# A change to a kernel

A Trainium2 kernel in raw Bass. Each change is traced through the code before it is run; then its result is given, and at the end why.

## The inputs

From the reference program:

~~~python
D_MODEL = 1024
BATCH = 1
SEQ = 256
DEPTH = 2
N_A_LAYERS = DEPTH // 2
N_B_LAYERS = DEPTH - N_A_LAYERS
N_DENSE = (DEPTH + 1) // 2
N_MOE = DEPTH // 2
RMS_EPS = 1e-6
A_HEADS = 4
A_INNER = D_MODEL
A_HEAD_DIM = A_INNER // A_HEADS
A_CONV = 4
A_CHUNK = 64
B_HEADS = 16
B_HEAD_DIM = D_MODEL // B_HEADS
B_KV_GROUPS = 4
B_REP = B_HEADS // B_KV_GROUPS
CMP_LEN = 32
CMP_STRIDE = 16
CMP_HIDDEN = 256
SEL_BLOCK = 64
SEL_TOPN = 16
WINDOW = 512
NSA_Q_BLOCK = 32
FORCED_SCORE = 1e4
FFN_DENSE = 2816
N_EXPERTS = 8
TOP_K = 2
FFN_EXPERT = 3584
FFN_TOKEN_BLOCK = 128
kernel_name = "yoco_mlstm_nsa_moe_block"
_drawn_inputs = setup_inputs
def setup_inputs(seed: int = 0) -> dict:
    key = jax.random.key(seed)
    ks = jax.random.split(key, 24)
    f32 = jnp.float32
    def nrm(k, shape, s):
        return jax.random.normal(k, shape, f32) * s
    D = D_MODEL
    HD = B_HEADS * B_HEAD_DIM
    GD = B_KV_GROUPS * B_HEAD_DIM
    i_bias = nrm(ks[4], (N_A_LAYERS, A_HEADS), 0.1)
    f_bias = jnp.linspace(3.0, 6.0, A_HEADS, dtype=f32)[None, :] + nrm(ks[5], (N_A_LAYERS, A_HEADS), 0.1)
    return {
        "x": nrm(ks[0], (BATCH, SEQ, D), 1.0),
        "norm_mix": 1.0 + nrm(ks[1], (DEPTH, D), 0.02),
        "norm_ffn": 1.0 + nrm(ks[2], (DEPTH, D), 0.02),
        "a_w_in": nrm(ks[3], (N_A_LAYERS, D, 4 * A_INNER + 2 * A_HEADS), D ** -0.5),
        "a_b_gate": jnp.concatenate([i_bias, f_bias], axis=-1),
        "a_conv": nrm(ks[6], (N_A_LAYERS, A_CONV, 2 * A_INNER), A_CONV ** -0.5),
        "a_norm_h": 1.0 + nrm(ks[7], (N_A_LAYERS, A_INNER), 0.02),
        "a_w_out": nrm(ks[8], (N_A_LAYERS, A_INNER, D), A_INNER ** -0.5),
        "norm_kv": 1.0 + nrm(ks[9], (D,), 0.02),
        "b_w_kv": nrm(ks[10], (D, 6 * GD), D ** -0.5),
        "b_cmp_pos": nrm(ks[11], (CMP_LEN, 2, B_HEAD_DIM), 0.02),
        "b_cmp_w1": nrm(ks[12], (2, CMP_LEN * B_HEAD_DIM, CMP_HIDDEN), (CMP_LEN * B_HEAD_DIM) ** -0.5),
        "b_cmp_w2": nrm(ks[13], (2, CMP_HIDDEN, B_HEAD_DIM), CMP_HIDDEN ** -0.5),
        "b_w_q": nrm(ks[14], (N_B_LAYERS, D, HD + 3 * B_HEADS), D ** -0.5),
        "b_b_gate": nrm(ks[15], (N_B_LAYERS, 3 * B_HEADS), 0.02),
        "b_w_out": nrm(ks[16], (N_B_LAYERS, HD, D), HD ** -0.5),
        "f_w_gu": nrm(ks[17], (N_DENSE, D, 2 * FFN_DENSE), D ** -0.5),
        "f_w_down": nrm(ks[18], (N_DENSE, FFN_DENSE, D), FFN_DENSE ** -0.5),
        "m_router": nrm(ks[19], (N_MOE, D, N_EXPERTS), D ** -0.5),
        "m_w_gu": nrm(ks[20], (N_MOE, N_EXPERTS, D, 2 * FFN_EXPERT), D ** -0.5),
        "m_w_down": nrm(ks[21], (N_MOE, N_EXPERTS, FFN_EXPERT, D), FFN_EXPERT ** -0.5),
        "norm_final": 1.0 + nrm(ks[22], (D,), 0.02),
    }
def setup_inputs(seed=0):
    import zlib
    import numpy as np
    out = dict(_drawn_inputs(seed))
    spreads = {}
    factors = {'norm_kv': 2.724, 'b_cmp_pos': 3.321, 'b_b_gate': 5.025, 'norm_final': 2.824}
    for name, (base, spread) in spreads.items():
        noise = np.random.default_rng([zlib.crc32(name.encode()), seed]).standard_normal(out[name].shape)
        drawn = base * np.exp(spread * noise) if base else spread * noise
        out[name] = __import__('jax').numpy.asarray(drawn.astype(out[name].dtype))
    for name, factor in factors.items():
        out[name] = (out[name] * factor).astype(out[name].dtype)
    return out
~~~

## The kernel

This version passes the check below. Parts that the changes do not touch are left out, as marked.

~~~python
import concourse.bass as bass
from concourse import mybir
from contextlib import ExitStack
P = 128
D, T = 1024, 256
NT, KD = T // P, D // P
HA, DA = 4, 256
HB, DB, G, R = 16, 64, 4, 4
NC_, CL, CS = 15, 32, 16
CH = 256
# ... lines 11 to 27 stand in the diff
C_BG = C_BIF + 2
C_POS = C_BG + 48
# ... lines 30 to 33 left out
def trunk(nc, x, packed, wts, moe, norm_ffn1, norm_final, out):
    F32, FR, I32 = mybir.dt.float32, mybir.dt.float32r, mybir.dt.int32
    ALU, ACT, AX = mybir.AluOpType, mybir.ActivationFunctionType, mybir.AxisListType
# ... lines 37 to 39 left out
    def sb(name, shape, dt=F32, at=None):
        size = 4
        for n in shape[1:]:
            size *= n
        if at is None:
# ... lines 45 to 53 stand in the diff
    ht_lo, _ = sb("ht_lo", [P, KD, T], FR)
    at_hi, a0 = sb("at_hi", [P, 22 * T], FR)
    at_lo, _ = sb("at_lo", [P, 22 * T], FR)
    arena_end = edge[0]
    sg, sg_at = sb("sg", [P, NT, 512])
    av, _ = sb("av", [P, NT, 512])
    pk, pk_at = sb("pk", [P, C_END])
    ws_hi, _ = sb("ws_hi", [P, KD, WS], FR)
    ws_lo, _ = sb("ws_lo", [P, KD, WS], FR)
    ident, _ = sb("ident", [P, P])
    tri_mask, tri_at = sb("tri_mask", [P, T])
    small, small_at = sb("small", [P, 512])
    sel_oh, _ = sb("sel_oh", [P, NT, P], FR)
    slot_iota, _ = sb("slot_iota", [P, P])
    rows, _ = sb("rows", [4, 8, T], F32, sg_at)
    o = a0
    qk, _ = sb("qk", [P, 16, T], F32, o); o += 16 * T * 4
    va, _ = sb("va", [P, NT, HA, DA + 1], F32, o); o += NT * HA * (DA + 1) * 4
    og, _ = sb("og", [P, NT, D], F32, o); o += NT * D * 4
    wd, _ = sb("wd", [P, HA, 384], F32, o); o += HA * 384 * 4
    pd, _ = sb("pd", [P, 2, 384], F32, o); o += 2 * 384 * 4
    nsel, _ = sb("nsel", [4, HA, P], F32, o); o += HA * P * 4
    assert o <= arena_end
    o = a0
    kt, _ = sb("kt", [P, 2, G, T], F32, o); o += 2 * G * T * 4
    vv, _ = sb("vv", [P, NT, 2, G * DB], F32, o); o += NT * 2 * G * DB * 4
    qt, _ = sb("qt", [P, 8, T], F32, o); o += 8 * T * 4
    ct_at = o
    ct, _ = sb("ct", [P, 2, G, T], F32, o); o += 2 * G * T * 4
    xf_at = o
    xf, _ = sb("xf", [P, XW], F32, o); o += (XW * 4 + 31) // 32 * 32
    hidt, _ = sb("hidt", [P, 2, 2, G * NC_], F32, o); o += 4 * G * NC_ * 4
    vbd, _ = sb("vbd", [P, G, R * DB], F32, o); o += G * R * DB * 4
    kc, _ = sb("kc", [P, G * NC_], F32, o); o += 64 * 4
    dat, _ = sb("dat", [P, NT, T], F32, o); o += NT * T * 4
    att, _ = sb("att", [P, 2, 2, 32], F32, o); o += 128 * 4
    gat, _ = sb("gat", [P, NT, 48], F32, o); o += 96 * 4
    coef, _ = sb("coef", [P, 2, 32], F32, o); o += 64 * 4
    assert o <= arena_end, (o, arena_end)
    xc_hi, _ = sb("xc_hi", [P, XW], FR, ct_at)
    xc_lo, _ = sb("xc_lo", [P, XW], FR, sg_at)
    hid, _ = sb("hid", [G * NC_, 2, CH], F32, small_at)
    sc, _ = sb("sc", [P, SC, 512], F32, xf_at)
    ptg = [sb("pt_even", [P, 4, R, P], F32, sg_at)[0], sb("pt_odd", [P, 4, R, P], F32, ct_at)[0]]
    pc, _ = sb("pc", [P, HB, 32], F32, small_at)
    hg_hi, _ = sb("hg_hi", [P, NT, D], FR, a0 + 28 * P * 4)
    hg_lo, _ = sb("hg_lo", [P, NT, D], FR, a0 + 22 * T * 4 + 28 * P * 4)
    pct, _ = sb("pct", [P, NT, 512], F32, xn_at)
    rows_g, _ = sb("rows_g", [P, D], F32, xn_at)
    y_hi, _ = sb("y_hi", [P, D], FR, xn_at)
    y_lo, _ = sb("y_lo", [P, D], FR, xn_at + D * 4)
    g1b, _ = sb("g1b", [P, D], F32, sg_at)
    gfb, _ = sb("gfb", [P, D], F32, ht_at)
    dcb, dcb_at = sb("dcb", [P, NT, HB, NC_])
    cval, _ = sb("cval", [P, NT, NC_])
    ones, _ = sb("ones", [P, P])
    tri1, _ = sb("tri1", [P, P])
    tri8, _ = sb("tri8", [P, NE, NE])
    selt, _ = sb("selt", [P, 2 * P], FR)
    gcol, _ = sb("gcol", [P, 1])
    iot, _ = sb("iot", [P, NE])
    tab, _ = sb("tab", [1, 32], I32)
    posj, _ = sb("posj", [P, NT, COLS])
    gatej, _ = sb("gatej", [P, NT, COLS])
    consts, _ = sb("consts", [P, 4])
    stats, _ = sb("stats", [P, 64])
    cmx, _ = sb("cmx", [P, 2, HB])
    big8, _ = sb("big8", [P, 2, NT * NE * NE], F32, dcb_at)
    rt, _ = sb("rt", [P, 16, NT * NE])
    picks, _ = sb("picks", [P, 12, NE], F32, dcb_at)
    pwork, _ = sb("pwork", [P, NT, 8, NE], F32, dcb_at + 12 * NE * 4)
    sgt, _ = sb("sgt", [P, 2, 4 * CAP_B], F32, pk_at)
    avt, _ = sb("avt", [P, 2, 4 * CAP_B], F32, pk_at + 8 * CAP_B * 4)
    fold, _ = sb("fold", [P, CAP_B], F32, tri_at)
    assert edge[0] <= nc.sbuf_usable_end, edge[0]
    B = [ctx.enter_context(nc.psum_tensor(f"bank{i}", [P, 512], F32)) for i in range(8)]
# ... lines 130 to 132 left out
    s_hi, s_lo, s_used, s_hh = sem("hi_ready"), sem("lo_ready"), sem("slot_used"), sem("half_hi_ready")
# ... lines 134 to 141 left out
    s_y, s_xu = sem("y_ready"), sem("x_updated")
# ... lines 143 to 159 left out
    s_cs, s_cb, s_ce, s_cp = sem("cmp_scores"), sem("cmp_biased"), sem("cmp_exp"), sem("cmp_probs")
    s_ct, s_ctc = sem("cmp_transposed"), sem("cmp_t_copied")
# ... lines 162 to 164 left out
    s_aoh, s_aol = sem("att_out_hi"), sem("att_out_lo")
    s_hgx, s_hgh, s_hgl = sem("gained"), sem("gained_hi"), sem("gained_lo")
    s_lg, s_le, s_lex = sem("logits"), sem("logits_shifted"), sem("logits_exp")
    s_selm, s_rank, s_tab = sem("chosen"), sem("ranked"), sem("jobs_ready")
# ... lines 169 to 174 left out
    QK0, V0, O0, WO0 = 0, 8, 12, 16
    FF0, DN0, KV0, W10, Q0, BO0, N0 = 20, 42, 53, 59, 63, 67, 71
# ... lines 177 to 184 stand in the diff
        if t == 0:
            engine.wait_ge(sem_, c + 1)
        else:
            engine.wait_ge(s_used, n + 1)
    def at_job(i, k, per, plus):
        return i * (2 * per) + (k * per + plus)
    block = ctx.enter_context(nc.Block())
    @block.sync
# ... lines 193 to 199 stand in the diff
        sp.dma_start(pk[:], packed).then_inc(s_pk, 16)
# ... lines 201 to 204 left out
        sp.wait_ge(s_tab, 1)
# ... lines 206 to 229 left out
        def step(ins):
            n[0] += 1
            ins.then_inc(s_pc, 1)
            pool.wait_ge(s_pc, n[0])
        step(g.memset(ident[:], 0.0))
        step(g.affine_select(out=ident[:], in_=ident[:], compare_op=ALU.not_equal, fill=1.0, base=0,
                             pattern=[[-1, P]], channel_multiplier=1))
# ... lines 237 to 241 left out
        step(g.affine_select(out=nsel[:], in_=nsel[:], compare_op=ALU.not_equal, fill=-1.0, base=0,
                             pattern=[[-1, HA], [0, P]], channel_multiplier=1))
        step(g.memset(tri_mask[:], 0.0))
        step(g.affine_select(out=tri_mask[:, 0:P], in_=tri_mask[:, 0:P], compare_op=ALU.is_ge, fill=NEG,
                             base=0, pattern=[[1, P]], channel_multiplier=-1))
# ... lines 247 to 270 left out
        step(g.affine_select(out=tri1[:], in_=tri1[:], compare_op=ALU.is_gt, fill=0.0, base=0,
                             pattern=[[1, P]], channel_multiplier=-1))
        step(g.memset(tri8[:], 1.0))
        step(g.affine_select(out=tri8[:], in_=tri8[:], compare_op=ALU.is_gt, fill=0.0, base=0,
                             pattern=[[1, NE], [-1, NE]], channel_multiplier=0))
# ... lines 276 to 287 left out
        for first in (0, CAP_B):
# ... lines 289 to 297 left out
    def _(act):
# ... lines 299 to 308 left out
        def split_half(n, second):
            if not second:
                act.wait_ge(landed[n % RAW], 16 * (n // RAW + 1))
                act.wait_ge(s_used, n - SPLIT + 1)
            w = slice(1024 * second, 1024 * second + 1024)
            a(w_hi[:, n % SPLIT, w], raw[:, n % RAW, w], ACT.Copy).then_inc(s_hi if second else s_hh, 1)
            if second:
                done[0] += 1
# ... lines 317 to 448 left out
        for i in range(4):
# ... lines 450 to 453 left out
            if i == 1:
                act.wait_ge(s_sf, 1)
                a(sc[0:WS, 2, 0:T], B[2][0:WS, 0:T], ACT.Copy).then_inc(s_sfc, 1)
# ... lines 457 to 460 left out
        def cmp_exp(t):
            act.wait_ge(s_cb, t + 1)
# ... lines 463 to 477 stand in the diff
                act.wait_ge(s_av, grp - 1)
# ... lines 479 to 485 stand in the diff
                  B[4 + grp % 2][0:64, :].rearrange("p (k o q) -> p o k q", k=2, o=2)[:, odd, :, :],
# ... lines 487 to 507 stand in the diff
        group_high(2 * G - 1)
# ... lines 509 to 524 left out
        def gathered_high(n, width=P):
            for h in range(2):
                act.wait_ge(s_gt, n + h + 1)
                a(ht_hi[:, 2 * h:2 * h + 2, :].rearrange("p k (o t) -> p (k o) t", o=2)[:, :, 0:width],
                  B[4 + h][:, :].rearrange("p (k t) -> p k t", k=4)[:, :, 0:width], ACT.Copy).then_inc(s_gah, 1)
        gathered_rows(0)
        gathered_high(0)
        def job(i, kind):
            nxt = [TURN]
            def split(m):
                while nxt[0] <= m:
# ... lines 536 to 542 stand in the diff
            def job_high(c):
                act.wait_ge(s_tp, at_job(i, kind, 7, 11 + c + 1))
                a(at_hi[:, 4 * c * P:(4 * c + 4) * P], B[4 + c % 2][:, :], ACT.Copy).then_inc(s_tph, 1)
            def silu_t(c):
                act.wait_ge(s_tp, at_job(i, kind, 7, 11 + c + 1))
                a(sgt[:, c % 2, :], B[4 + c % 2][:, 0:4 * CAP_B], ACT.Silu).then_inc(s_sgt, 1)
# ... lines 549 to 558 left out
            if kind == 0:
# ... lines 560 to 567 left out
                split(28 + AHEAD)
                job_high(6)
# ... lines 570 to 591 stand in the diff
            gathered_high(at_job(i, kind, 2, 2), P if kind else CAP_B)
            split(JOB_SLOTS - 1 + AHEAD)
# ... lines 594 to 611 left out
    def _(dve):
        v = nc.vector
        done, ch = [0], [0]
        def split_to(m):
# ... lines 616 to 628 stand in the diff
        def step(ins):
            ch[0] += 1
            ins.then_inc(s_dc, 1)
            dve.wait_ge(s_dc, ch[0])
# ... lines 633 to 644 left out
        def residual(stage, banks, last_slot):
            for n, b in enumerate(banks):
                t, half = divmod(n, 2)
# ... lines 648 to 766 left out
        def token_blocks():
            for c in range(2):
# ... lines 769 to 771 left out
                for g in range(G):
                    src = ct[:, c, g, :]
                    blocks = bass.AP(src.tensor, src.offset, [list(src.ap[0]), [2, 16], [CS, NC_]])
# ... lines 775 to 811 left out
        def cmp_bias(t):
            dve.wait_ge(s_cs, 2 * t + 2)
# ... lines 814 to 839 stand in the diff
                dve.wait_ge(s_at, n - SC + 1)
            dst = sc[:, n % SC, 0:2 * lk].rearrange("p (b k) -> p b k", b=2)
            step(v.scalar_tensor_tensor(
                dst, dat[:, t, 0:lk].rearrange("p (o k) -> p o k", o=1).broadcast_to([P, 2, lk]),
                float(2.0 ** (-8.0 * (h + 1) / HB)), B[n % 3][:, 0:2 * lk].rearrange("p (b k) -> p b k", b=2),
# ... lines 845 to 851 stand in the diff
            v.tensor_tensor(coef[:, :, n:n + 1], coef[:, :, n:n + 1],
                            gat[:, t, 3 * h + 1:3 * h + 3].rearrange("p (b o) -> p b o", o=1), ALU.mult).then_inc(s_cf, 1)
            dve.wait_ge(s_cf, n + 1)
# ... lines 855 to 861 stand in the diff
                v.tensor_tensor(ht_lo[dst], B[4 + grp % 2][0:64, :].rearrange("p (k o q) -> p o k q", k=2, o=2)[:, odd, :, :],
                                ht_hi[dst].bitcast(F32), ALU.subtract).then_inc(s_aol, 1)
        dve.wait_ge(s_const, 4)
# ... lines 865 to 884 stand in the diff
        split_to(N0 - 2 + AHEAD)
# ... lines 886 to 893 left out
        def one_hot(j, cap=P):
# ... lines 895 to 901 left out
        L = r[0]
# ... lines 903 to 906 left out
        for t in range(NT):
            mine = L[:, t, :].rearrange("p (e o) -> p e o", o=1).broadcast_to([P, NE, NE])
            other = L[:, t, :].rearrange("p (o e) -> p o e", o=1).broadcast_to([P, NE, NE])
# ... lines 910 to 922 left out
        cnt = r[7][:, 0, :]
# ... lines 924 to 929 left out
        step(v.tensor_tensor(rf[2], rf[2], rf[5], ALU.mult))
        step(v.tensor_reduce(r[4][:, :, 1], r[2], AX.X, ALU.add))
# ... lines 932 to 999 stand in the diff
                v.tensor_tensor(ht_lo[:, 2 * h:2 * h + 2, :].rearrange("p k t -> p (k t)"), B[4 + h][:, :],
                                ht_hi[:, 2 * h:2 * h + 2, :].rearrange("p k t -> p (k t)").bitcast(F32),
                                ALU.subtract).then_inc(s_gal, 1)
        def gathered_low_b(n):
            for h in range(2):
                dve.wait_ge(s_gah, n + h + 1)
                both = ht_hi[:, 2 * h:2 * h + 2, :].rearrange("p k (o t) -> p (k o) t", o=2)
                v.tensor_tensor(both[:, :, CAP_B:P], B[4 + h][:, :].rearrange("p (k t) -> p k t", k=4)[:, :, CAP_B:P],
                                both[:, :, 0:CAP_B].bitcast(F32), ALU.subtract).then_inc(s_gal, 1)
        gathered_low(0)
        split_to(N0 - 1 + TURN)
        def job(i, kind):
            nxt = [TURN]
            def split(m):
# ... lines 1014 to 1021 stand in the diff
                dst = slice(4 * c * P, (4 * c + 4) * P)
                v.tensor_tensor(at_lo[:, dst], B[4 + c % 2][:, :], at_hi[:, dst].bitcast(F32), ALU.subtract).then_inc(s_tpl, 1)
# ... lines 1024 to 1030 left out
            def low_b(c):
# ... lines 1032 to 1034 left out
                v.tensor_tensor(both[:, :, CAP_B:P], avt[:, c % 2, :].rearrange("p (k t) -> p k t", k=4),
                                both[:, :, 0:CAP_B].bitcast(F32), ALU.subtract).then_inc(s_tpl, 1)
            if kind == 0:
                for c in range(7):
# ... lines 1039 to 1060 stand in the diff
            else:
                one_hot(bass.ds(i * 2 + (kind + 1), 1), P if kind else CAP_B)
# ... lines 1063 to 1066 left out
                gathered_low_b(at_job(i, kind, 2, 2))
# ... lines 1068 to 1074 stand in the diff
            split(JOB_SLOTS - 2 + AHEAD)
            dve.wait_ge(s_gc, at_job(i, kind, 1, 1))
            for h in range(2):
# ... lines 1078 to 1091 stand in the diff
        pairs = dve.value_load(tab[0:1, 0:1], min_val=PAIRS, max_val=PAIRS_MAX)
        with dve.Fori(1, pairs) as i:
# ... lines 1094 to 1101 left out
    def _(pe):
        mm = nc.tensor.matmul
        def mm3(out_, sh, sl, mh, ml, first, last):
            mm(out_, sh, mh, start=first, stop=False)
            mm(out_, sh, ml, start=False, stop=False)
            return mm(out_, sl, mh, start=False, stop=last)
# ... lines 1108 to 1124 left out
        def features(n, bank, fresh=None):
# ... lines 1126 to 1134 left out
        def wide(n, b, banks, kt0, nkt, first, last, sem_, hi=hth, lo=htl, fresh=None):
# ... lines 1136 to 1145 left out
        def down(n, banks, kt0, first, last, hi=hth, lo=htl, fresh=None):
# ... lines 1147 to 1158 left out
        def small_features(bank, fresh=None):
# ... lines 1160 to 1320 left out
        for i in range(1, 4):
# ... lines 1322 to 1326 left out
            if i == 2:
                pe.wait_ge(s_sfc, 1)
                small_tokens(B[2], sc[0:WS, 2, 0:T]).then_inc(s_ng, 1)
        pe.wait_ge(s_kc, 5)
        def cmp_scores(t, odd, pairs):
            for pair in pairs:
# ... lines 1333 to 1339 stand in the diff
                if odd == 0:
                    pe.wait_ge(s_cs, 2 * t + 1)
        def cmp_transpose(t):
            pe.wait_ge(s_cp, t + 1)
            for g in range(G):
                ins = nc.tensor.transpose(B[7][:, g * P:(g + 1) * P],
# ... lines 1346 to 1352 stand in the diff
                pe.wait_ge(s_ab, n - 2)
# ... lines 1354 to 1360 stand in the diff
                pe.wait_ge(s_atc, n - 1)
            for b in range(blocks):
# ... lines 1363 to 1373 stand in the diff
            if j < 2 * (t + 1):
# ... lines 1375 to 1387 left out
        for n in range(2 * HB):
            if n + 3 < 2 * HB:
                head_scores(n + 3)
            if n > R:
# ... lines 1392 to 1405 stand in the diff
                    group_part(2 * G - 1, j)
# ... lines 1407 to 1438 left out
        def gu(s, bank, i, kind):
            n = N0 + s
            pe.wait_ge(s_lo, at_job(i, kind, JOB_SLOTS, n + 1))
            half = s % 2
            for k in range(4):
                kk = 4 * half + k
# ... lines 1445 to 1454 stand in the diff
        gather(2)
# ... lines 1456 to 1462 left out
        def job(i, kind):
# ... lines 1464 to 1470 left out
            def folded_t(c):
# ... lines 1472 to 1475 left out
                for half, src in enumerate((sg, av)):
                    for j in range(4):
                        to = (4 * half + j) * CAP_B
                        ins = mm(B[4 + c % 2][:, to:to + CAP_B], src[:, c % 2, j * P:(j + 1) * P], fold[:],
# ... lines 1480 to 1485 stand in the diff
                    if kind:
# ... lines 1487 to 1492 left out
                else:
# ... lines 1494 to 1501 stand in the diff
                        job_t(6)
# ... lines 1503 to 1519 left out
                pe.wait_ge(s_lo, at_job(i, kind, JOB_SLOTS, n + 1))
                pe.wait_ge(s_tpl, at_job(i, kind, 7, 11 + d // 2 + 1))
                for half in range(2):
                    for k in range(2):
                        kk = 2 * d + k
                        w = slice(half * 512, half * 512 + 512)
# ... lines 1526 to 1534 stand in the diff
                ins.then_inc(s_used, 1)
# ... lines 1536 to 1540 left out
            for n, b in enumerate((1, 7, 5, 2)):
                t, half = divmod(n, 2)
# ... lines 1543 to 1601 left out
    for n, part in enumerate(parts):
# ... lines 1603 to 1605 left out
        for n, part in enumerate(gated(kp(f["m_w_gu"][0, e]), kp(f["m_w_down"][0, e]), FE)):
# ... lines 1607 to 1616 left out
~~~

## The check

Each version is built for the chip and then run in the instruction-level simulator with its race detector on. The run must end, and the outputs must be finite and agree with the reference within bounds. A version can fail by a data race, a semaphore race, a deadlock, NaN or inf, wrong values, a read of memory that it has not written, or a refusal by the build. The simulator fills memory that was never written with NaN and refuses most reads of bytes that still belong to an earlier tile. The race detector takes semaphore waits and drains, with what follows from them, as order. Queue order serves between TensorE's matmuls and transposes, except in the row-tile case below; on another engine it does not order a compute instruction's write after an earlier compute instruction's read, whatever the distance. It also counts as data races, when nothing orders them, two engines on one PSUM bank and 32-partition quadrant, reads included; two matmuls from different row tiles of one tiling mode into one bank and quadrant; and two Pool instructions in which different Q7 cores both read or both write the same 16 partitions, the cores being counted from each operand's start partition. A wait on an engine's compute instruction covers its earlier compute instructions. Most reads of SBUF or PSUM bytes last written under another tensor's name are refused, padding included.

## Change 1, to the kernel above

~~~diff
--- before.py
+++ after.py
@@ -11,17 +11,19 @@
 FD, NE, FE = 2816, 8, 3584
 EPS = 1e-6
 NEG = -1e30
+ORDER = [(t, g) for half in (0, 2) for t in (1, 0) for g in (half, half + 1)]
+FIRST_T = ORDER[0][0]
 SLOT = 2048
-RAW, SPLIT = 7, 3
+RAW, SPLIT = 7, 4
 JOB_SLOTS = 7 * 4 + 14
 PAIRS, PAIRS_MAX = NE // 2, NE // 2 + 4
 CAP_B = 64
 COLS = 2 * PAIRS_MAX + 2
 XW = 2 * 16 * G * NC_ + 12
 XM = G * NC_ + 12
-AHEAD = 2
+AHEAD = 3
 SC = 4
-TURN = 3
+TURN = 4
 C_GAIN = 0
 C_CONV = C_GAIN + 56
 C_BIF = C_CONV + 64
@@ -45,9 +47,9 @@
             at = edge[0]
             edge[0] = (at + size + 31) // 32 * 32
         return nc.alloc_sbuf_tensor_at(name, list(shape), dt, offset=at), at
-    raw, _ = sb("raw", [P, RAW, SLOT])
+    raw, raw_at = sb("raw", [P, RAW, SLOT])
     w_hi, _ = sb("w_hi", [P, SPLIT, SLOT], FR)
-    w_lo, _ = sb("w_lo", [P, SPLIT, SLOT], FR)
+    w_lo, _ = sb("w_lo", [P, RAW, SLOT], FR, raw_at)
     xs, _ = sb("xs", [P, NT, D])
     xn, xn_at = sb("xn", [P, NT, D])
     ht_hi, ht_at = sb("ht_hi", [P, KD, T], FR)
@@ -177,8 +179,13 @@
     def job_slot(e, s):
         return moe[e, s, :, :].rearrange("e p n -> p (e n)")
     def weights(buf, n, b):
-        ring = {id(raw): RAW}.get(id(buf), SPLIT)
+        ring = {id(raw): RAW, id(w_lo): RAW}.get(id(buf), SPLIT)
         return buf[:, n % ring, :].rearrange("p (a b) -> p a b", b=b)
+    def head(n):
+        t, g = ORDER[n // R]
+        return t, R * g + n % R
+    def cmp_tile(i):
+        return FIRST_T if i == 0 else 1 - FIRST_T
     def num_banks(h):
         return (B[4], B[5]) if h == HA - 1 else (B[6], B[7])
     def tile_ready(engine, sem_, c, t, n):
@@ -193,7 +200,7 @@
     def _(sp):
         def load(n, src, base=0, off=0):
             if base or n >= RAW:
-                sp.wait_ge(s_lo, off + n - RAW + 1)
+                sp.wait_ge(s_used, off + n - RAW + 1)
             sp.dma_start(raw[:, n % RAW, :], src).then_inc(landed[n % RAW], 16)
         sp.dma_start(xs[:, 0, :], x[0, 0:P, :]).then_inc(s_x[0], 16)
         sp.dma_start(xs[:, 1, :], x[0, P:T, :]).then_inc(s_x[1], 16)
@@ -463,15 +470,15 @@
             a(pc[:, :, 0:NC_], pc[:, :, 0:NC_], ACT.Exp).then_inc(s_ce, 1)
         def cmp_t(t):
             act.wait_ge(s_ct, t + 1)
-            a(pct[:, t, :], B[7][:, :], ACT.Copy).then_inc(s_ctc, 1)
+            a(pct[:, cmp_tile(t), :], B[7][:, :], ACT.Copy).then_inc(s_ctc, 1)
         def head_exp(n):
-            lk = P * (n // HB + 1)
+            lk = P * (head(n)[0] + 1)
             act.wait_ge(s_ab, n + 1)
             for b in range(2):
                 v = sc[:, n % SC, b * lk:(b + 1) * lk]
                 a(v, v, ACT.Exp, bias=att[:, 0, b, n:n + 1], accum_out=att[:, 1, b, n:n + 1]).then_inc(s_ae, 1)
         def head_t(n):
-            blocks = 2 * (n // HB + 1)
+            blocks = 2 * (head(n)[0] + 1)
             act.wait_ge(s_at, n + 1)
             grp = n // R
             if grp >= 2:
@@ -479,7 +486,7 @@
             a(ptg[grp % 2][:, 0:blocks, n % R, :], B[(3, 6)[n % 2]][:, 0:blocks * P].rearrange("p (b q) -> p b q", b=blocks),
               ACT.Copy).then_inc(s_atc, 1)
         def group_high(grp):
-            t, g = divmod(grp, G)
+            t, g = ORDER[grp]
             act.wait_ge(s_av, grp + 1)
             for odd in range(2):
                 a(ht_hi[64 * odd:64 * odd + 64, 2 * g:2 * g + 2, t * P:(t + 1) * P],
@@ -487,21 +494,21 @@
                   ACT.Copy).then_inc(s_aoh, 1)
         head_exp(0)
         for n in range(2 * HB):
-            first = sc[:, n % SC, 0:P * (n // HB + 1)]
+            first = sc[:, n % SC, 0:P * (head(n)[0] + 1)]
             act.wait_ge(s_cf, n + 1)
             a(first, first, ACT.Copy, scale=coef[:, 0, n:n + 1]).then_inc(s_sca, 1)
             if n + 1 < 2 * HB:
                 head_exp(n + 1)
-            if n in (2, 14):
-                cmp_exp(n // 14)
+            if n in (2, 8):
+                cmp_exp(n // 8)
             if n:
                 head_t(n - 1)
-            if n in (4, 18):
-                cmp_t(n // 18)
+            if n in (4, 12):
+                cmp_t(n // 12)
             if n > 2 * R and n % R == 1:
                 group_high(n // R - 2)
             if n in (24, 26):
-                split_half(BO0 + 2, n == 26)
+                split_half(BO0 + 3, n == 26)
         head_t(2 * HB - 1)
         group_high(2 * G - 2)
         split_to(BO0 + 3)
@@ -536,7 +543,7 @@
                     n = N0 + nxt[0]
                     act.wait_ge(landed[n % RAW], at_job(i, kind, 16 * JOB_SLOTS // RAW, 16 * (n // RAW + 1)))
                     act.wait_ge(s_used, at_job(i, kind, JOB_SLOTS, n - SPLIT + 1))
-                    a(w_hi[:, n % SPLIT, :], raw[:, n % RAW, :], ACT.Copy).then_inc(s_hi, 1)
+                    a(w_hi[:, (n + kind * JOB_SLOTS) % SPLIT, :], raw[:, n % RAW, :], ACT.Copy).then_inc(s_hi, 1)
                     nxt[0] += 1
             def used(s):
                 act.wait_ge(s_used, at_job(i, kind, JOB_SLOTS, N0 + s + 1))
@@ -570,22 +577,22 @@
                 split(28 + 2 + AHEAD)
             else:
                 for c in range(7):
-                    split(4 * c + 3)
+                    split(4 * c + 4)
                     if c:
                         silu_t(c - 1)
                     used(4 * c + 1)
                     if c >= 2:
                         act.wait_ge(s_tp, at_job(i, kind, 7, 11 + c - 1))
                     a(sg[:, c % 2, :], B[0][:, :], ACT.Copy).then_inc(s_silu, 1)
-                    split(4 * c + 4)
+                    split(4 * c + 5)
                     if c:
                         high_b(c - 1)
-                    split(4 * c + 5)
+                    split(4 * c + 6)
                     used(4 * c + 3)
                     a(av[:, c % 2, :], B[1][:, :], ACT.Copy).then_inc(s_mul, 1)
-                split(28 + 3)
+                split(28 + 4)
                 silu_t(6)
-                split(28 + 4)
+                split(28 + 5)
                 high_b(6)
             gathered_rows(at_job(i, kind, 2, 2))
             split(28 + 4 + AHEAD)
@@ -616,13 +623,13 @@
             while done[0] <= min(m, N0 - 1 + TURN):
                 n = done[0]
                 dve.wait_ge(s_hi, n + 1)
-                v.tensor_tensor(w_lo[:, n % SPLIT, :], raw[:, n % RAW, :], w_hi[:, n % SPLIT, :].bitcast(F32),
+                v.tensor_tensor(w_lo[:, n % RAW, :], raw[:, n % RAW, :], w_hi[:, n % SPLIT, :].bitcast(F32),
                                 ALU.subtract).then_inc(s_lo, 1)
                 done[0] += 1
         def split_half(n, second):
             dve.wait_ge(s_hi if second else s_hh, n + 1 if second else 1)
             w = slice(1024 * second, 1024 * second + 1024)
-            ins = v.tensor_tensor(w_lo[:, n % SPLIT, w], raw[:, n % RAW, w], w_hi[:, n % SPLIT, w].bitcast(F32), ALU.subtract)
+            ins = v.tensor_tensor(w_lo[:, n % RAW, w], raw[:, n % RAW, w], w_hi[:, n % SPLIT, w].bitcast(F32), ALU.subtract)
             if second:
                 ins.then_inc(s_lo, 1)
                 done[0] += 1
@@ -814,26 +821,26 @@
             if t:
                 dve.wait_ge(s_ct, t)
             p = pc[:, :, 0:NC_]
-            step(v.tensor_tensor(p, B[7][:, :].rearrange("p (h n) -> p h n", n=32)[:, :, 0:NC_], dcb[:, t, :, :], ALU.add))
+            step(v.tensor_tensor(p, B[7][:, :].rearrange("p (h n) -> p h n", n=32)[:, :, 0:NC_], dcb[:, cmp_tile(t), :, :], ALU.add))
             step(v.tensor_reduce(cmx[:, 0, :], p, AX.X, ALU.max))
             v.tensor_tensor(p, p, cmx[:, 0, :].rearrange("p (h o) -> p h o", o=1).broadcast_to([P, HB, NC_]),
                             ALU.subtract).then_inc(s_cb, 1)
         def cmp_sums(t):
             dve.wait_ge(s_ce, t + 1)
             p = pc[:, :, 0:NC_]
-            step(v.tensor_tensor(p, p, cval[:, t, :].rearrange("p (o n) -> p o n", o=1).broadcast_to([P, HB, NC_]),
+            step(v.tensor_tensor(p, p, cval[:, cmp_tile(t), :].rearrange("p (o n) -> p o n", o=1).broadcast_to([P, HB, NC_]),
                                  ALU.mult))
             step(v.tensor_reduce(cmx[:, 1, :], p, AX.X, ALU.add))
         def cmp_probs(t):
             p = pc[:, :, 0:NC_]
             step(v.tensor_scalar(cmx[:, 1, :], cmx[:, 1, :], 1e-30, None, ALU.max))
             step(v.reciprocal(cmx[:, 1, :], cmx[:, 1, :]))
-            gv = gat[:, t, :].rearrange("p (h b) -> p h b", b=3)
+            gv = gat[:, cmp_tile(t), :].rearrange("p (h b) -> p h b", b=3)
             step(v.tensor_tensor(cmx[:, 1, :], cmx[:, 1, :], gv[:, :, 0], ALU.mult))
             v.tensor_tensor(p, p, cmx[:, 1, :].rearrange("p (h o) -> p h o", o=1).broadcast_to([P, HB, NC_]),
                             ALU.mult).then_inc(s_cp, 1)
         def head_bias(n):
-            t, h = divmod(n, HB)
+            t, h = head(n)
             lk = P * (t + 1)
             dve.wait_ge(s_as, n + 1)
             if n >= SC:
@@ -845,7 +852,7 @@
                 ALU.mult, ALU.add))
             v.tensor_reduce(att[:, 0, :, n:n + 1], dst, AX.X, ALU.max, negate=True).then_inc(s_ab, 1)
         def head_scale(n):
-            t, h = divmod(n, HB)
+            t, h = head(n)
             lk = P * (t + 1)
             dve.wait_ge(s_ae, 2 * n + 2)
             step(v.reciprocal(coef[:, :, n:n + 1], att[:, 1, :, n:n + 1]))
@@ -855,7 +862,7 @@
             last = sc[:, n % SC, lk:2 * lk]
             v.tensor_scalar(last, last, coef[:, 1, n:n + 1], None, ALU.mult).then_inc(s_scd, 1)
         def group_low(grp):
-            t, g = divmod(grp, G)
+            t, g = ORDER[grp]
             dve.wait_ge(s_aoh, 2 * grp + 2)
             for odd in range(2):
                 dst = (slice(64 * odd, 64 * odd + 64), slice(2 * g, 2 * g + 2), slice(t * P, (t + 1) * P))
@@ -865,20 +872,19 @@
         head_bias(0)
         head_bias(1)
         for n in range(2 * HB):
-            t, h = divmod(n, HB)
             head_scale(n)
             if n + 2 < 2 * HB:
                 head_bias(n + 2)
-            if n in (1, 13):
-                cmp_bias(n // 13)
-            if n in (2, 15):
-                cmp_sums(n // 15)
-            if n in (2, 16):
-                cmp_probs(n // 16)
+            if n in (1, 7):
+                cmp_bias(n // 7)
+            if n in (2, 9):
+                cmp_sums(n // 9)
+            if n in (2, 10):
+                cmp_probs(n // 10)
             if n > 2 * R and n % R == 2:
                 group_low(n // R - 2)
             if n in (25, 27):
-                split_half(BO0 + 2, n == 27)
+                split_half(BO0 + 3, n == 27)
         group_low(2 * G - 2)
         split_to(BO0 + 3)
         group_low(2 * G - 1)
@@ -932,68 +938,80 @@
         step(v.reciprocal(r[4][:, :, 2], r[4][:, :, 1]))
         step(v.tensor_tensor(r[9], r[2], r[4][:, :, 2:3].broadcast_to([P, NT, NE]), ALU.mult))
         v.tensor_copy(gatej[:, :, 0:1], r[9][:, :, 0:1]).then_inc(s_gates, 1)
-        def job_tables():
-            key, order, number, large = r[8][:, 0, :], r[8][:, 1, :], r[10][:, 0, :], r[10][:, 1, :]
-            cap, over, rank = r[11][:, 0, :], r[11][:, 1, :], r[12][:, 0, :]
-            v.memset(posj[:, :, NE:COLS], -1.0).then_inc(s_dc, 1)
-            v.memset(gatej[:, :, NE:COLS], 0.0).then_inc(s_dc, 1)
-            v.memset(rt[:, 14:16, :], 0.0).then_inc(s_dc, 1)
-            v.tensor_copy(key[:, 1:NE], cnt[:, 1:NE]).then_inc(s_dc, 1)
-            ch[0] += 4
-            step(v.memset(key[:, 0:1], -1.0))
+        key, order, number, large = r[8][:, 0, :], r[8][:, 1, :], r[10][:, 0, :], r[10][:, 1, :]
+        cap, over, rank = r[11][:, 0, :], r[11][:, 1, :], r[12][:, 0, :]
+        above, tie = pwork[:, 0, :, :], pwork[:, 1, :, :]
+        early, late = slice(1, NE), slice(NE, NE + 8, 2)
+        def each(row, n):
+            return row.rearrange("p (o e) -> p o e", o=1).broadcast_to([P, n, NE])
+        def ids(first, n):
+            return iot[:, first:first + n].rearrange("p (k o) -> p k o", o=1).broadcast_to([P, n, NE])
+        def spread(table, src, first, n, cols):
+            pick = picks[:, first:first + n, :].rearrange("p (o k) e -> p o k e", o=1).broadcast_to([P, NT, n, NE])
+            work = pwork[:, :, 0:n, :]
+            step(v.tensor_tensor(work, pick, src.rearrange("p t (o e) -> p t o e", o=1)
+                                 .broadcast_to([P, NT, n, NE]), ALU.mult))
+            step(v.tensor_reduce(table[:, :, cols], work, AX.X, ALU.add))
+        def job_tables(part):
             mine = key.rearrange("p (e o) -> p e o", o=1).broadcast_to([P, NE, NE])
             other = key.rearrange("p (o e) -> p o e", o=1).broadcast_to([P, NE, NE])
-            above, tie = pwork[:, 0, :, :], pwork[:, 1, :, :]
-            v.tensor_tensor(above, mine, other, ALU.is_gt).then_inc(s_dc, 1)
-            ch[0] += 1
-            step(v.tensor_tensor(tie, mine, other, ALU.is_equal))
-            step(v.tensor_tensor(tie, tie, tri8[:], ALU.mult))
-            step(v.tensor_tensor(above, above, tie, ALU.add))
-            step(v.tensor_reduce(order, above, AX.X, ALU.add))
-            v.tensor_scalar(large, order, 4.5, None, ALU.is_gt).then_inc(s_dc, 1)
-            v.tensor_scalar(number, order, 2.0, -1.0, ALU.mult, ALU.add).then_inc(s_dc, 1)
-            ch[0] += 2
-            step(v.tensor_scalar(order, order, 0.0, None, ALU.is_equal))
-            step(v.scalar_tensor_tensor(number, large, -7.0, number, ALU.mult, ALU.add))
-            v.tensor_tensor(number, number, order, ALU.add).then_inc(s_dc, 1)
-            ch[0] += 1
-            step(v.tensor_tensor(large, large, order, ALU.add))
-            step(v.tensor_scalar(cap, large, float(P - CAP_B), float(CAP_B), ALU.mult, ALU.add))
-            step(v.tensor_tensor(over, cnt, cap, ALU.is_gt))
-            step(v.tensor_tensor_scan(rank, ones[:, 0:NE], over, 0.0, ALU.mult, ALU.add))
-            def each(row, n):
-                return row.rearrange("p (o e) -> p o e", o=1).broadcast_to([P, n, NE])
-            def ids(first, n):
-                return iot[:, first:first + n].rearrange("p (k o) -> p k o", o=1).broadcast_to([P, n, NE])
-            v.tensor_tensor(picks[:, 0:NE, :], each(number, NE), ids(0, NE), ALU.is_equal).then_inc(s_dc, 1)
-            ch[0] += 1
-            step(v.tensor_tensor(picks[:, NE:12, :], each(rank, 4), ids(1, 4), ALU.is_equal))
-            step(v.tensor_tensor(picks[:, NE:12, :], picks[:, NE:12, :], each(over, 4), ALU.mult))
-            row = rt[:, 14:16, :].rearrange("p a b -> p (a b)")
-            names = pwork.rearrange("p t k e -> p (t k) e")[0:1, 0:12, :]
-            step(v.tensor_tensor(names, picks[0:1, :, :],
-                                 iot[0:1, :].rearrange("p (o e) -> p o e", o=1).broadcast_to([1, 12, NE]), ALU.mult))
-            v.tensor_scalar(row[0:1, 0:1], rank[0:1, NE - 1:NE], float(PAIRS), None, ALU.add).then_inc(s_dc, 1)
-            v.tensor_reduce(row[0:1, 1:1 + NE], names[:, 0:NE, :], AX.X, ALU.add).then_inc(s_dc, 1)
-            ch[0] += 2
-            step(v.tensor_reduce(row[0:1, 1 + NE:1 + NE + 8:2], names[:, NE:12, :], AX.X, ALU.add))
-            v.tensor_copy(tab[0:1, 0:32], row[0:1, 0:32]).then_inc(s_tab, 1)
-            def spread(table, src, first, n, cols):
-                pick = picks[:, first:first + n, :].rearrange("p (o k) e -> p o k e", o=1).broadcast_to([P, NT, n, NE])
-                work = pwork[:, :, 0:n, :]
-                step(v.tensor_tensor(work, pick, src.rearrange("p t (o e) -> p t o e", o=1)
-                                     .broadcast_to([P, NT, n, NE]), ALU.mult))
-                step(v.tensor_reduce(table[:, :, cols], work, AX.X, ALU.add))
-            early, late = slice(1, NE), slice(NE, NE + 8, 2)
-            spread(posj, r[6], 1, NE - 1, early)
-            spread(gatej, r[9], 1, NE - 1, early)
-            spread(gatej, r[9], NE, 4, late)
-            step(v.tensor_tensor(r[6], r[6], cap.rearrange("p (o e) -> p o e", o=1).broadcast_to([P, NT, NE]),
-                                 ALU.subtract))
-            spread(posj, r[6], NE, 4, late)
-            v.tensor_scalar(posj[:, :, early], posj[:, :, early], -1.0, None, ALU.add).then_inc(s_dc, 1)
-            ch[0] += 1
-            step(v.tensor_scalar(posj[:, :, late], posj[:, :, late], -1.0, None, ALU.add))
+            if part == 0:
+                v.memset(posj[:, :, NE:COLS], -1.0).then_inc(s_dc, 1)
+                v.memset(gatej[:, :, NE:COLS], 0.0).then_inc(s_dc, 1)
+                v.memset(rt[:, 14:16, :], 0.0).then_inc(s_dc, 1)
+                v.tensor_copy(key[:, 1:NE], cnt[:, 1:NE]).then_inc(s_dc, 1)
+                ch[0] += 4
+                step(v.memset(key[:, 0:1], -1.0))
+            elif part == 1:
+                v.tensor_tensor(above, mine, other, ALU.is_gt).then_inc(s_dc, 1)
+                ch[0] += 1
+                step(v.tensor_tensor(tie, mine, other, ALU.is_equal))
+                step(v.tensor_tensor(tie, tie, tri8[:], ALU.mult))
+            elif part == 2:
+                step(v.tensor_tensor(above, above, tie, ALU.add))
+                step(v.tensor_reduce(order, above, AX.X, ALU.add))
+            elif part == 3:
+                v.tensor_scalar(large, order, 4.5, None, ALU.is_gt).then_inc(s_dc, 1)
+                v.tensor_scalar(number, order, 2.0, -1.0, ALU.mult, ALU.add).then_inc(s_dc, 1)
+                ch[0] += 2
+                step(v.tensor_scalar(order, order, 0.0, None, ALU.is_equal))
+                step(v.scalar_tensor_tensor(number, large, -7.0, number, ALU.mult, ALU.add))
+            elif part == 4:
+                v.tensor_tensor(number, number, order, ALU.add).then_inc(s_dc, 1)
+                ch[0] += 1
+                step(v.tensor_tensor(large, large, order, ALU.add))
+                step(v.tensor_scalar(cap, large, float(P - CAP_B), float(CAP_B), ALU.mult, ALU.add))
+            elif part == 5:
+                step(v.tensor_tensor(over, cnt, cap, ALU.is_gt))
+                step(v.tensor_tensor_scan(rank, ones[:, 0:NE], over, 0.0, ALU.mult, ALU.add))
+            elif part == 6:
+                v.tensor_tensor(picks[:, 0:NE, :], each(number, NE), ids(0, NE), ALU.is_equal).then_inc(s_dc, 1)
+                ch[0] += 1
+                step(v.tensor_tensor(picks[:, NE:12, :], each(rank, 4), ids(1, 4), ALU.is_equal))
+                step(v.tensor_tensor(picks[:, NE:12, :], picks[:, NE:12, :], each(over, 4), ALU.mult))
+            elif part == 7:
+                row = rt[:, 14:16, :].rearrange("p a b -> p (a b)")
+                names = pwork.rearrange("p t k e -> p (t k) e")[0:1, 0:12, :]
+                step(v.tensor_tensor(names, picks[0:1, :, :],
+                                     iot[0:1, :].rearrange("p (o e) -> p o e", o=1).broadcast_to([1, 12, NE]), ALU.mult))
+                v.tensor_scalar(row[0:1, 0:1], rank[0:1, NE - 1:NE], float(PAIRS), None, ALU.add).then_inc(s_dc, 1)
+                v.tensor_reduce(row[0:1, 1:1 + NE], names[:, 0:NE, :], AX.X, ALU.add).then_inc(s_dc, 1)
+                ch[0] += 2
+                step(v.tensor_reduce(row[0:1, 1 + NE:1 + NE + 8:2], names[:, NE:12, :], AX.X, ALU.add))
+                v.tensor_copy(tab[0:1, 0:32], row[0:1, 0:32]).then_inc(s_tab, 1)
+            elif part == 8:
+                spread(posj, r[6], 1, NE - 1, early)
+                v.tensor_scalar(posj[:, :, early], posj[:, :, early], -1.0, None, ALU.add).then_inc(s_dc, 1)
+                ch[0] += 1
+            elif part == 9:
+                spread(gatej, r[9], 1, NE - 1, early)
+            elif part == 10:
+                spread(gatej, r[9], NE, 4, late)
+                step(v.tensor_tensor(r[6], r[6], cap.rearrange("p (o e) -> p o e", o=1).broadcast_to([P, NT, NE]),
+                                     ALU.subtract))
+            else:
+                spread(posj, r[6], NE, 4, late)
+                step(v.tensor_scalar(posj[:, :, late], posj[:, :, late], -1.0, None, ALU.add))
         def gathered_low(n):
             for h in range(2):
                 dve.wait_ge(s_gah, n + h + 1)
@@ -1014,8 +1032,8 @@
                 while nxt[0] <= m:
                     n = N0 + nxt[0]
                     dve.wait_ge(s_hi, at_job(i, kind, JOB_SLOTS, n + 1))
-                    v.tensor_tensor(w_lo[:, n % SPLIT, :], raw[:, n % RAW, :], w_hi[:, n % SPLIT, :].bitcast(F32),
-                                    ALU.subtract).then_inc(s_lo, 1)
+                    v.tensor_tensor(w_lo[:, n % RAW, :], raw[:, n % RAW, :],
+                                    w_hi[:, (n + kind * JOB_SLOTS) % SPLIT, :].bitcast(F32), ALU.subtract).then_inc(s_lo, 1)
                     nxt[0] += 1
             def job_low(c):
                 dve.wait_ge(s_tph, at_job(i, kind, 7, 11 + c + 1))
@@ -1039,22 +1057,24 @@
                     split(4 * c + 1 + AHEAD)
                     if c:
                         job_low(c - 1)
+                        if isinstance(i, int):
+                            job_tables(2 * c - 2)
                     split(4 * c + 3 + AHEAD)
                     dve.wait_ge(s_used, at_job(i, kind, JOB_SLOTS, N0 + 4 * c + 4))
                     dve.wait_ge(s_silu, at_job(i, kind, 7, 12 + c + 1))
                     dve.wait_ge(s_tp, at_job(i, kind, 7, 11 + c))
                     v.tensor_tensor(av[:, 0, :], sg[:, 0, :], B[1][:, :], ALU.mult).then_inc(s_mul, 1)
-                    if c == 1 and isinstance(i, int):
-                        job_tables()
+                    if c and isinstance(i, int):
+                        job_tables(2 * c - 1)
             else:
                 for c in range(7):
                     split(4 * c + 2)
                     if c:
                         product_t(c - 1)
-                    split(4 * c + 3)
+                    split(4 * c + 5)
                     if c:
                         low_b(c - 1)
-                    split(4 * c + 5)
+                    split(4 * c + 6)
             dve.wait_ge(s_gs, at_job(i, kind, 1, 1))
             if isinstance(i, int):
                 one_hot(slice(2 * i + kind + 1, 2 * i + kind + 2), P if kind else CAP_B)
@@ -1068,7 +1088,7 @@
             else:
                 split(28 + 2)
                 product_t(6)
-                split(28 + 4)
+                split(28 + 5)
                 low_b(6)
                 split(28 + 4 + AHEAD)
                 gathered_low(at_job(i, kind, 2, 2))
@@ -1078,14 +1098,13 @@
                 dve.wait_ge(s_yh, at_job(i, kind, 2, h + 1))
                 v.scalar_tensor_tensor(y_lo[:, h * 512:(h + 1) * 512], B[2 + h][:, :], gcol[:, 0:1],
                                        y_hi[:, h * 512:(h + 1) * 512].bitcast(F32), ALU.mult, ALU.subtract).then_inc(s_yl, 1)
-            split(JOB_SLOTS - 1 + AHEAD)
             for n, b in enumerate((1, 7, 5, 2)):
                 t, half = divmod(n, 2)
                 dve.wait_ge(s_scat, at_job(i, kind, 4, n + 1))
                 dve.wait_ge(s_xu, at_job(i, kind, 4, 9 + n))
                 xv = xs[:, t, half * 512:(half + 1) * 512]
                 v.tensor_tensor(xv, xv, B[b][:, :], ALU.add).then_inc(s_xu, 1)
-            split(JOB_SLOTS - 1 + TURN)
+                split(JOB_SLOTS + 1 + min(n + 1, TURN - 2))
         job(0, 0)
         job(0, 1)
         dve.wait_ge(s_tab, 1)
@@ -1333,7 +1352,7 @@
                 h = 2 * pair + odd
                 lo = 64 * odd
                 g = h // R
-                ins = mm(B[7][:, h * 32:h * 32 + NC_], qt[lo:lo + 64, pair, t * P:(t + 1) * P],
+                ins = mm(B[7][:, h * 32:h * 32 + NC_], qt[lo:lo + 64, pair, cmp_tile(t) * P:(cmp_tile(t) + 1) * P],
                          kc[lo:lo + 64, g * NC_:(g + 1) * NC_], start=True, stop=True)
             if pairs[-1] == HB // 2 - 1:
                 ins.then_inc(s_cs, 1)
@@ -1346,7 +1365,7 @@
                                           pc[:, g * R:(g + 1) * R, :].rearrange("p h n -> p (h n)"), ident[:])
             ins.then_inc(s_ct, 1)
         def head_scores(n):
-            t, h = divmod(n, HB)
+            t, h = head(n)
             lk = P * (t + 1)
             lo = 64 * (h % 2)
             if n >= 3:
@@ -1354,7 +1373,7 @@
             mm(B[n % 3][:, 0:2 * lk], qt[lo:lo + 64, h // 2, t * P:(t + 1) * P], kt[lo:lo + 64, :, h // R, 0:lk],
                start=True, stop=True).then_inc(s_as, 1)
         def head_transpose(n):
-            blocks = 2 * (n // HB + 1)
+            blocks = 2 * (head(n)[0] + 1)
             pe.wait_ge(s_sca, n + 1)
             pe.wait_ge(s_scd, n + 1)
             if n >= 2:
@@ -1363,11 +1382,10 @@
                 ins = nc.tensor.transpose(B[(3, 6)[n % 2]][:, b * P:(b + 1) * P], sc[:, n % SC, b * P:(b + 1) * P], ident[:])
             ins.then_inc(s_at, 1)
         def group_part(grp, j):
-            t, g = divmod(grp, G)
+            t, g = ORDER[grp]
             if j == 0:
                 pe.wait_ge(s_atc, R * (grp + 1))
-                if g == 0:
-                    pe.wait_ge(s_ctc, t + 1)
+                pe.wait_ge(s_ctc, 1 if t == FIRST_T else 2)
                 if grp >= 2:
                     pe.wait_ge(s_aol, 2 * (grp - 1))
             bank = B[4 + grp % 2]
@@ -1392,14 +1410,14 @@
                 group_part((n - 1) // R - 1, (n - 1) % R)
             if n == 5:
                 pe.wait_ge(s_ctc, 1)
-            if 5 <= n < 13:
-                cmp_scores(1, (n - 5) // 4, range(2 * ((n - 5) % 4), 2 * ((n - 5) % 4) + 2))
+            if n in (5, 6):
+                cmp_scores(1, n - 5, range(HB // 2))
             head_transpose(n)
-            if n in (3, 17):
-                cmp_transpose(n // 17)
+            if n in (3, 11):
+                cmp_transpose(n // 11)
         group_part(2 * G - 2, R - 1)
         for k in range(4):
-            pe.wait_ge(s_aol, 10 + 2 * k)
+            pe.wait_ge(s_aol, 2 * (1 + max(ORDER.index((t, k)) for t in range(NT))))
             down(BO0 + k, (0, 1, 2, 7), 2 * k, k == 0, k == 3)
             if k == 0:
                 for j in range(R):
@@ -1445,10 +1463,10 @@
                 hi = ht_hi[:, kk // 2, (kk % 2) * P:(kk % 2) * P + P]
                 if kind == 0:
                     lo = ht_lo[:, kk // 2, (kk % 2) * P:(kk % 2) * P + P]
-                    ins = mm3(bank[:, :], hi, lo, weights(w_hi, n, 512)[:, k, :], weights(w_lo, n, 512)[:, k, :],
+                    ins = mm3(bank[:, :], hi, lo, weights(w_hi, n + kind * JOB_SLOTS, 512)[:, k, :], weights(w_lo, n, 512)[:, k, :],
                               kk == 0, kk == 7)
                 else:
-                    mm(bank[:, :], hi, weights(w_hi, n, 512)[:, k, :], start=kk == 0, stop=False)
+                    mm(bank[:, :], hi, weights(w_hi, n + kind * JOB_SLOTS, 512)[:, k, :], start=kk == 0, stop=False)
                     ins = mm(bank[:, :], hi, weights(w_lo, n, 512)[:, k, :], start=False, stop=kk == 7)
             ins.then_inc(s_used, 1)
         pe.wait_ge(s_hgl, 2)
@@ -1480,6 +1498,8 @@
                                  start=True, stop=True)
                 ins.then_inc(s_tp, 1)
             for c in range(7):
+                if c == 2:
+                    pe.wait_ge(s_xu, at_job(i, kind, 4, 12))
                 if c:
                     pe.wait_ge(s_silu, at_job(i, kind, 7, 12 + c))
                     gu(4 * c, B[0], i, kind)
@@ -1494,8 +1514,6 @@
                     pe.wait_ge(s_xu, at_job(i, kind, 4, 9))
                 gu(4 * c + 2, B[1], i, kind)
                 gu(4 * c + 3, B[1], i, kind)
-                if c == 0:
-                    pe.wait_ge(s_xu, at_job(i, kind, 4, 12))
             for d in range(14):
                 if d == 1:
                     if kind == 0:
@@ -1526,9 +1544,9 @@
                         hi, first, last = at_hi[:, kk * P:(kk + 1) * P], d == 0 and k == 0, d == 13 and k == 1
                         if kind == 0:
                             ins = mm3(B[2 + half][:, :], hi, at_lo[:, kk * P:(kk + 1) * P],
-                                      weights(w_hi, n, 1024)[:, k, w], weights(w_lo, n, 1024)[:, k, w], first, last)
+                                      weights(w_hi, n + kind * JOB_SLOTS, 1024)[:, k, w], weights(w_lo, n, 1024)[:, k, w], first, last)
                         else:
-                            mm(B[2 + half][:, :], hi, weights(w_hi, n, 1024)[:, k, w], start=first, stop=False)
+                            mm(B[2 + half][:, :], hi, weights(w_hi, n + kind * JOB_SLOTS, 1024)[:, k, w], start=first, stop=False)
                             ins = mm(B[2 + half][:, :], hi, weights(w_lo, n, 1024)[:, k, w], start=False, stop=last)
                     if d == 13 and half == 0:
                         ins.then_inc(s_y, 1)
~~~

### Trace

1. Hunks in order.
- Constants: `ORDER`, `FIRST_T`; SPLIT 3→4, AHEAD 2→3, TURN 3→4.
- `w_lo` becomes RAW slots at `raw_at`, sharing bytes with `raw`.
- `weights` ring for w_lo; `head`, `cmp_tile`.
- SP load waits on `s_used` instead of `s_lo`.
- ACT, DVE, PE attention: heads follow ORDER, second compressed pass moves to n=5..12, `split_half` takes slot BO0+3.
- Job w_hi index becomes `(n + kind * JOB_SLOTS) % SPLIT`; split bounds shift.
- `job_tables` is cut into 12 parts over c=1..6.
- DVE job tail: splits move between the xs adds.
- PE: `s_xu` wait for 12 moves from the end of c=0 to the start of c=2; attention output waits on `s_aol` are recomputed.

2. Space: w_lo frees 3·8192 B and w_hi adds 8192 B, so the total shrinks.

3. Does sharing raw and w_lo break name or order rules? The DMA writes raw[n%7]; ACT reads it and increments s_hi; DVE waits `s_hi, n + 1`, reads raw and writes w_lo at the very same elements. PE reads w_lo after s_lo. Reads of raw precede w_lo writes, and w_lo reads follow them, so names match. The in-place subtract is fp32, two inputs, equal addresses; `tensor_tensor` has no two-port mode by the Trainium skill's VectorE page, so no half-tile reordering applies. Could PE read `raw` itself, given `id(raw): RAW`? The earlier code reloaded raw on s_lo alone, before PE's use, so a PE read there would already have raced.

4. Reload: `sp.wait_ge(s_used, off + n - RAW + 1)` means slot n-7 was consumed. The increment sits on a slot's last matmul, and TensorE matmuls finish in program order by the same skill's TensorE page. PE had waited s_lo for that slot, so DVE and ACT are finished too. Cycle? Load 70 needs s_used 64 (slot 63, Q0), available before attention ends; load 74 needs 68, given by down(67). ACT split of n needs n-3, weaker than what PE has passed. No cycle.

5. w_hi ring across jobs: 42 mod 4 = 2. Kind 0 prefetches s=42 as (71+42)%4 = 1; kind 1 reads s=0 at (71+42)%4 = 1. Kind 1 prefetches s=42 at (71+84)%4 = 3; the next pair reads 71%4 = 3. The raw index uses 42%7 = 0. All four users (ACT, DVE, gu, the down loop) carry the offset. WAR: slot n waits for use of n-4, the same residue.

6. Split counts. SPLIT, AHEAD and TURN all rise by one, so n-SPLIT+1 at every AHEAD site is unchanged. Slot BO0+3=70 needs s_used 67, as slot 69 did with SPLIT 3. Kind 1 at c: DVE takes 4c+2, product_t, 4c+5, low_b, 4c+6; ACT makes 4c+4, 4c+5 after the sg copy, 4c+6 after high_b. For c=3, slot 17 needs slot 13 used, already past; slot 16 likewise. Slot 4c+6 needs slot 4c+2 used, which has its lo by `split(4c + 2)`. Tail: split 33 needs slot 29 (d=1), which needs only s_tpl for chunk 0 and lo 29 ≤ 30. No circular wait is found in printed lines.

7. DVE job tail: splits reach 43 before, 44 at n=0, 45 at n=1, and 45 = JOB_SLOTS-1+TURN. Slot 45 needs slot 41 used, which precedes the scatter on PE. ACT's matching final split is in left-out lines, as is SP's loop that must land slot 45.

8. Moved `s_xu` wait. The scatter uses banks 1, 7, 5, 2. At c=0 PE writes B0 and, after the wait for 9, B1. At c=1 it writes B0, B1 and transposes chunk 0 into B[4]. B[5] comes first with chunk 1 in c=2, after the new wait; B2 comes in the down loop. Chunk numbering agrees with DVE's `s_tp` threshold 11+c at trip c. The bank hazard is covered.

9. Job tables: calls 2c-2 and 2c-1 for c=1..6 give 0,1,…,10,11, every part once. Unwaited instructions increment s_dc with ch adjusted, except the copy into tab, which increments s_tab, and the next `step` waits for all; part 8's last subtract is covered by part 9's first step. Nothing printed in between writes rt, picks or pwork; the early/late swap touches disjoint columns, and `r[6]` is reduced by cap only after the early spread. `one_hot` for job 1 comes after c=6, hence after part 11. s_tab now comes at c=4. SP waits there after its fixed loads; the left-out lines must cover expert 0's slots. Key 0 is set to -1 so expert 0 is known without the tables, which fits that.

10. Attention order: n=0..7 are t=1, g=0,1; n=8..15 t=0; then g=2,3 likewise. Head parity stays n%2, and `s_ab, n - 2` still separates row tiles per bank. sc at t=1 uses all 512 columns from the start: slot 3 reaches past xf's 7744 B into hidt by 448 B. Is hidt still read? head_bias(3) waits s_as 4, behind `pe.wait_ge(s_kc, 5)` and PE's earlier reads, so it is free. pt_even now fills sg and av at once; xc_lo there was read by earlier PE work that the transposes follow.

11. Second compressed pass: PE n=5 waits s_ctc 1 (ACT n=4), writes odd=0 and n=6 waits s_cs 3, so the row tiles in B7 are ordered. DVE n=7 needs s_cs 4; ACT n=8 needs s_cb 2; DVE n=9, 10; PE n=11 transposes; ACT n=12 copies. group_part(2) starts at n=13, t=0, with s_ctc 2. Each link points to an earlier trip. pct, dcb, cval and gat all use cmp_tile, matching t in group_part.

12. Output: s_aol waits are 6, 8, 14, 16 for k=0..3 (last indices 2, 3, 6, 7), exactly two per group. Group 7 runs inside k=0, so 16 is reachable. The first wait falls from 10 to 6; are B0..B2 free? head_transpose(31) waited s_scd 32, which follows head_bias(31) on DVE, and B7's copy is covered by s_ctc 2.

13. dat, vv and qt for t=1 are now needed first; their producers are left out, though `s_const, 4` and the projections precede the loop.

14. No fault follows from the printed lines. The riskiest new access is the DMA into raw over w_lo, closed by the s_used wait; the remaining risk is in unseen SP and ACT loops. The forecast is a pass.

Verdict before the run: it passes the check (chance of passing: 77 in 100).

### Result

The version passed the check. It also gave the right result on a Trainium2 chip.

## Why change 1 passed

A near version failed with a data race:

~~~text
RaceCondition: Single-core race (core 0)
WRITE(w_hi_50) without proper synchronization with prior op READ(w_hi_50) which is PE instruction #3254, but this WRITE is only synchronized with PE instructions through #3241.
Prior Instruction I-9158 :  PE Matmult wait:S[lo_ready]>=114 out=[dt.float32@bank0_set:[[512, 128], [1, 512]]] in=[dt.float32r@w_hi_50_set+6144:[[8192, 128], [1, 512]], dt.float32r@ht_hi_54_set:[[2048, 128], [1, 128]]] start_tensor_calc=True stop_tensor_calc=False tile_size=(128, 128) tile_position=(0, 0) 
[cut]
~~~

From that version to this one:

~~~diff
--- before.py
+++ after.py
@@ -544,5 +544,5 @@
                     act.wait_ge(landed[n % RAW], at_job(i, kind, 16 * JOB_SLOTS // RAW, 16 * (n // RAW + 1)))
                     act.wait_ge(s_used, at_job(i, kind, JOB_SLOTS, n - SPLIT + 1))
-                    a(w_hi[:, n % SPLIT, :], raw[:, n % RAW, :], ACT.Copy).then_inc(s_hi, 1)
+                    a(w_hi[:, (n + kind * JOB_SLOTS) % SPLIT, :], raw[:, n % RAW, :], ACT.Copy).then_inc(s_hi, 1)
                     nxt[0] += 1
             def used(s):
@@ -1033,6 +1033,6 @@
                     n = N0 + nxt[0]
                     dve.wait_ge(s_hi, at_job(i, kind, JOB_SLOTS, n + 1))
-                    v.tensor_tensor(w_lo[:, n % RAW, :], raw[:, n % RAW, :], w_hi[:, n % SPLIT, :].bitcast(F32),
-                                    ALU.subtract).then_inc(s_lo, 1)
+                    v.tensor_tensor(w_lo[:, n % RAW, :], raw[:, n % RAW, :],
+                                    w_hi[:, (n + kind * JOB_SLOTS) % SPLIT, :].bitcast(F32), ALU.subtract).then_inc(s_lo, 1)
                     nxt[0] += 1
             def job_low(c):
@@ -1464,8 +1464,8 @@
                 if kind == 0:
                     lo = ht_lo[:, kk // 2, (kk % 2) * P:(kk % 2) * P + P]
-                    ins = mm3(bank[:, :], hi, lo, weights(w_hi, n, 512)[:, k, :], weights(w_lo, n, 512)[:, k, :],
+                    ins = mm3(bank[:, :], hi, lo, weights(w_hi, n + kind * JOB_SLOTS, 512)[:, k, :], weights(w_lo, n, 512)[:, k, :],
                               kk == 0, kk == 7)
                 else:
-                    mm(bank[:, :], hi, weights(w_hi, n, 512)[:, k, :], start=kk == 0, stop=False)
+                    mm(bank[:, :], hi, weights(w_hi, n + kind * JOB_SLOTS, 512)[:, k, :], start=kk == 0, stop=False)
                     ins = mm(bank[:, :], hi, weights(w_lo, n, 512)[:, k, :], start=False, stop=kk == 7)
             ins.then_inc(s_used, 1)
@@ -1545,7 +1545,7 @@
                         if kind == 0:
                             ins = mm3(B[2 + half][:, :], hi, at_lo[:, kk * P:(kk + 1) * P],
-                                      weights(w_hi, n, 1024)[:, k, w], weights(w_lo, n, 1024)[:, k, w], first, last)
+                                      weights(w_hi, n + kind * JOB_SLOTS, 1024)[:, k, w], weights(w_lo, n, 1024)[:, k, w], first, last)
                         else:
-                            mm(B[2 + half][:, :], hi, weights(w_hi, n, 1024)[:, k, w], start=first, stop=False)
+                            mm(B[2 + half][:, :], hi, weights(w_hi, n + kind * JOB_SLOTS, 1024)[:, k, w], start=first, stop=False)
                             ins = mm(B[2 + half][:, :], hi, weights(w_lo, n, 1024)[:, k, w], start=False, stop=last)
                     if d == 13 and half == 0:
~~~

The easiest break is the w_hi ring across jobs. SPLIT is now 4 and JOB_SLOTS is 42, so 42 mod 4 is 2; with SPLIT 3 the remainder was 0 and `n % SPLIT` carried over.

A kind 0 job prefetches the next job's first four slots as n = 113 to 116, places 1, 2, 3, 0. Kind 1 counts them again from 71, which plain `n % SPLIT` puts at 3, 0, 1, 2. `(n + kind * JOB_SLOTS) % SPLIT` makes kind 1 start at 1. Its own prefetch, 155 % 4 = 3, meets the next pair's 71 % 4 = 3, since 84 is a multiple of 4.

The near version lacks that offset in all four hunks. Its read waits `lo_ready` >= 114 = 42 + 71 + 1, so it is kind 1's slot 0; +6144 is 3 × 2048, place 3. The unordered write is likely ACT's kind 0 prefetch of n = 115, also place 3: it waits s_used 112, the end of slot 111. The following slot has 12 matmuls, which fits #3241 and #3254. The read would also have been of another slot's weights (values not run).

Rule, from the code: a slot's writer and readers need one index, and its wait must cover that place's last reader.

The trace in hindsight. The forecast was right, and step 5 decided it: its residues 1, 1, 3, 3 recount correctly, and it names the four users that the near version lacked.

Step 11 is false in "n=6 waits s_cs 3": the wait stands under `if odd == 0`, and `cmp_scores(1, n - 5, ...)` has odd = 0 at n = 5, so PE waits for 3 there, before n = 6 writes. The ordering conclusion stands.

Step 6 is false in "slot 16 likewise": ACT makes slot 16 in `split(4 * c + 4)` at the start of trip 3, before `used(4 * c + 1)`, when its last explicit wait was `used(4 * c + 3)` of trip 2 (slot 11). So slot 12 is not yet known to be used, and the split itself waits for it. PE can still reach slot 12, whose lo DVE made in trip 2, so no circular wait follows. The step's "needs only" for slot 29 also passes over the `if d == 1:` branch, whose lines for kind 1 are not printed.

The other recounted numbers hold: 448 B, the s_aol waits 6, 8, 14, 16, and splits 43, 44, 45.

Steps 7, 9 and 13 rested on left-out SP, ACT or producer lines, and step 8 partly on unprinted transpose calls. The check settles these for the simulated run, and the chip result was right.

To carry over. When a ring's depth changes in a loop whose slot numbers restart each job, check the slots per job modulo the new depth, and check that the prefetch writer, the splitter and every reader use the same offset.
